# A change to a kernel

A Trainium2 kernel in Tile. Each change is traced through the code before it is run; then its result is given, and at the end why.

## The inputs

From the reference program:

~~~python
D_MODEL = 1024
BATCH = 1
SEQ = 2048
DEPTH = 1
N_META = 16
D_SSM = D_MODEL // 2
D_POOL = D_MODEL - D_SSM
SSM_GROUP = 16
SSM_GROUPS = D_SSM // SSM_GROUP
SSM_STATE = 64
POOL_WINDOWS = (2, 4, 8, 16)
POOL_GROUPS = len(POOL_WINDOWS)
POOL_GROUP_DIM = D_POOL // POOL_GROUPS
D_FF = ((8 * D_MODEL // 3 + 255) // 256) * 256
STEP_MIN = 1e-3
STEP_MAX = 1e-1
EPS = 1e-6
_first_inputs = first_inputs
_narrow_inputs = first_inputs
CHUNK = 64
D_MIX = D_MODEL
D_ATT = D_MIX // 2
N_ATT_HEADS = 8
ATT_HEAD_DIM = D_ATT // N_ATT_HEADS
LEFT_CHUNKS = 8
BAND = (LEFT_CHUNKS + 1) * CHUNK
REL_CLIP = 128
D_GLA_V = D_MIX - D_ATT
N_GLA_HEADS = 4
D_GLA_K = D_GLA_V // 2
GLA_HEAD_K = D_GLA_K // N_GLA_HEADS
GLA_HEAD_V = D_GLA_V // N_GLA_HEADS
GLA_LOW_RANK = 16
GLA_TAU = 16.0
D_PLE = 256
LN_EPS = 1e-5
RMS_EPS = 1e-6
DEEPNORM_ALPHA = (2.0 * DEPTH) ** 0.25
DEEPNORM_BETA = (8.0 * DEPTH) ** -0.25
D_IN_PROJ = 4 * D_ATT + 2 * D_GLA_K + 2 * D_GLA_V + GLA_LOW_RANK
def setup_inputs(seed=0):
    out = dict(first_inputs(seed))
    for name, value in second_inputs(seed + 1).items():
        if name != "x":
            out[name + "_2"] = value
    return out
def setup_inputs(seed=0):
    import zlib
    import numpy as np
    out = dict(_drawn_inputs(seed))
    spreads = {}
    factors = {}
    for name, (base, spread) in spreads.items():
        noise = np.random.default_rng([zlib.crc32(name.encode()), seed]).standard_normal(out[name].shape)
        drawn = base * np.exp(spread * noise) if base else spread * noise
        out[name] = __import__('jax').numpy.asarray(drawn.astype(out[name].dtype))
    for name, factor in factors.items():
        out[name] = (out[name] * factor).astype(out[name].dtype)
    return out
~~~

## The kernel

This version passes the check below. Parts that the changes do not touch are left out, as marked.

~~~python
from contextlib import ExitStack
import concourse.bass as bass
import concourse.tile as tile
from concourse import mybir
F32 = mybir.dt.float32
F32R = mybir.dt.float32r
I32 = mybir.dt.int32
AF = mybir.ActivationFunctionType
ALU = mybir.AluOpType
PSUM = bass.MemoryType.PSUM
D = 1024
KT = 8
# ... lines 13 to 15 left out
BLOCKS = ((0, 272), (272, 384), (656, 384), (1040, 384), (1424, 384), (1808, 256))
NBLK = len(BLOCKS)
NB = 384
T = 8
NCH = L // T
NCR = S // T
# ... lines 22 to 24 left out
NFF = 22
EPS = 1e-6
# ... lines 27 to 30 left out
class Build:
# ... lines 32 to 37 left out
    def ts(self, o, x, s1, op0, s2=None, op1=None, eng=None):
        kw = {} if op1 is None else {"op1": op1}
        (eng or self.dve).tensor_scalar(out=o, in0=x, scalar1=s1, scalar2=s2, op0=op0, **kw)
    def stt(self, o, x, s, y, op0, op1):
        return self.dve.scalar_tensor_tensor(out=o, in0=x, scalar=s, in1=y, op0=op0, op1=op1)
    def fn(self, o, x, func, **kw):
        return self.act.activation(out=o, in_=x, func=func, **kw)
    def load(self, o, i):
        self.nc.sync.dma_start(out=o, in_=i)
    def store(self, o, i):
        self.nc.scalar.dma_start(out=o, in_=i)
    def rstd(self, p, ps, n, scale, eps, name, bufs=1, keep=None):
        v = (keep or p).tile([128, n], F32, tag=name, name=name, bufs=bufs)
        self.ts(v, ps, scale, ALU.mult, eps, ALU.add)
        return self.rsqrt(p, v, n)
    def rsqrt(self, p, v, n):
        y = p.tile([128, n], F32, tag="rs_y", name="rs_y")
        self.fn(y, v, AF.Abs_reciprocal_sqrt)
        t = p.tile([128, n], F32, tag="rs_t", name="rs_t")
        self.tt(t, y, y, ALU.mult)
        self.stt(t, t, -0.5, v, ALU.mult, ALU.mult)
        self.stt(v, t, 1.5, y, ALU.add, ALU.mult)
        return v
    def load_raw(self, wp, src, shape, keep=None, eng=None):
        if keep is not None and keep is self.fin:
            raw = keep.tile(shape, F32, tag=f"wr{shape[1]}", name="wr", bufs=1)
        else:
            raw = wp.tile(shape, F32, tag="wr", name="wr", bufs=2)
        self.load(raw, src)
        return raw, wp, shape, keep, eng
    def split_w(self, raw, wp, shape, keep=None, eng=None):
# ... lines 69 to 74 left out
        bufs, n = wp.bufs, ""
# ... lines 76 to 83 left out
        hi = p.tile(shape, F32R, tag="wh" + n, name="wh", bufs=bufs)
        self.fn(hi, raw, AF.Copy)
        lo = p.tile(shape, F32R, tag="wl" + n, name="wl", bufs=bufs)
        self.tt(lo, raw, hi.bitcast(F32), ALU.subtract, eng=eng or self.pool)
# ... lines 88 to 90 left out
    def weights(self, stage):
        a, sh = self.a, [128, KT, 128]
        if stage == "out":
            for _ in range(3):
                for m in range(8):
                    yield a["w_out"][m], sh, None, None if m % 2 else self.dve
            return
        for _ in range(2):
            for j in range(NFF):
                yield a["w_down"][j], sh, None, None
        if stage == "down0":
            return
        for _ in range(2):
            for src, n in (("w_av", 256), ("w_in_2", 16), ("w_gv", 264), ("w_in_2", 20)):
                if src == "w_in_2":
                    for m in range(n - 16 and 16, n):
                        yield a[src][m], sh, None, None
                else:
                    for i in range(4):
                        yield a[src][i // 2, i % 2], [128, 4, n], None, None
        def gate(m, keep=None):
            yield a["w_ple_gate_2"][m], sh, keep, self.dve if m % 2 else None
            yield a["w_ple_2"][m], [128, 2, 128], keep, self.dve
        for b in range(4):
            for m in range(8):
                yield a["w_out_2"][m], sh, None, self.dve if m % 2 else None
                if b == 3 and m >= 3:
                    yield from gate(m, self.fin)
            for m in range(8 if b < 3 else 3):
                yield from gate(m)
    def get_w(self, ahead=1):
        def more():
            d = next(self.w_all, None)
            if d is not None:
                self.w_raw.append(self.load_raw(self.wp, *d))
            return bool(self.w_raw)
        while len(self.w_next) < 1 + ahead and (self.w_raw or more()):
            self.w_next.append(self.split_w(*self.w_raw.pop(0)))
        if not self.w_raw:
            more()
        return self.w_next.pop(0)
    def mm3(self, ps, hi, lo, xh, xl, first=True, last=True):
# ... lines 133 to 167 left out
    def phase_mix(self):
# ... lines 169 to 180 left out
        with ExitStack() as ctx:
            sp = self.sp = ctx.enter_context(tc.tile_pool(name="ssm", bufs=1))
            psx = self.psx = ctx.enter_context(tc.tile_pool(name="psx", bufs=2, space=PSUM))
            xp = ctx.enter_context(tc.tile_pool(name="xa", bufs=1, side="right"))
            wp = self.wpa = ctx.enter_context(tc.tile_pool(name="wpa", bufs=4, side="right"))
            psa = ctx.enter_context(tc.tile_pool(name="psa", bufs=4, space=PSUM, side="right"))
            self.rq = xp.tile([128, 16], F32, name="rq")
            self.rt = xp.tile([128, 17], F32, name="rt")
            self.dve.memset(self.rt, 1.0)
            with tc.tile_pool(name="sst", bufs=1) as self.st_:
                ws = []
                for b in range(NBLK):
# ... lines 193 to 200 left out
                    for m in range(4):
                        us.append(self.mix_u(b, m, ws[m], xh, xl, xp, psa))
                        next(us[m], None)
                        if m == 1:
                            self.mix_rstd(b, psa)
                            for u in us:
                                next(u, None)
# ... lines 208 to 213 left out
            self.sr = ctx.enter_context(tc.tile_pool(name="ssr", bufs=2))
            self.ssm_stat_setup()
            gen, self.ssm_n = self.ssm_all(), 0
            ws = [self.load_w(wp, a["w_in_v"][q], [128, KT, 128], eng=self.dve if q % 2 else None) for q in range(4)]
            todo, n, prev = [], 0, None
            for b in range(NBLK):
                xh, xl = self.mix_load(b, xp)
                for i, c in self.tiles_of(b):
                    vt = self.mix_v(i, c, ws, xh, xl, xp, psa)
                    if prev is not None:
                        todo.append(self.mix_pool(i, vt, prev, xp, psa))
                        if len(todo) > 1:
                            next(todo[-2], None)
                        if len(todo) > 2:
                            next(todo[-3], None)
                        if len(todo) > 3:
# ... lines 230 to 236 stand in the diff
                    next(t, None)
                todo.pop(0)
            for _ in gen:
                pass
            self.ssm_rstd()
    def tiles_of(self, b):
        t0, n = BLOCKS[b]
        out, c = [], 0
        if b == 0:
            out.append((0, slice(0, NMETA)))
            c = NMETA
        while c < n:
            out.append((1 + (t0 + c - NMETA) // 128, slice(c, c + 128)))
            c += 128
        return out
    def mix_bands(self, xp):
# ... lines 253 to 260 left out
        for m, w in enumerate(WINDOWS):
# ... lines 262 to 275 left out
        self.same = self.sr.tile([128, T, 16], F32, name="same", bufs=1)
# ... lines 277 to 282 left out
        ps = self.psx.tile([128, NCR], F32, tag="y", name="yst")
        self.pe.matmul(ps, lhsT=self.same.rearrange("p a b -> p (a b)"), rhs=self.yacc, start=True, stop=True)
# ... lines 285 to 298 left out
    def mix_load(self, b, xp):
        a, g1 = self.a, self.vec["norm1_g"]
        t0, n = BLOCKS[b]
        xv = a["x"].rearrange("(k p) t -> p k t", p=128)
        his, los = [], []
        for q in range(4):
            raw = xp.tile([128, 2, NB], F32, tag="xraw", name="xraw", bufs=3)[:, :, 0:n]
# ... lines 306 to 316 left out
    def mix_square(self, b, xp):
        t0 = BLOCKS[b][0]
# ... lines 319 to 324 left out
    def mix_rstd(self, b, psa):
        tiles = self.tiles_of(b)
        t0, n = BLOCKS[b]
# ... lines 328 to 331 left out
        ps = psa.tile([128, NB], F32, tag="acc", name="r1_ps")
# ... lines 333 to 338 left out
    def mix_u(self, b, m, w, xh, xl, xp, psa):
        hi, lo = w
        t0, n = BLOCKS[b]
        ps = psa.tile([128, NB], F32, tag="acc", name="acc")[:, 0:n]
# ... lines 343 to 351 left out
    def mix_v(self, i, c, ws, xh, xl, xp, psa):
        n = c.stop - c.start
        ps = psa.tile([128, 512], F32, tag="acc", name="acc")
        for k in range(KT):
# ... lines 356 to 359 left out
            self.pe.matmul(ps[0:n], lhsT=xl[k][:, c], rhs=hi, start=False, stop=(k == KT - 1))
# ... lines 361 to 363 left out
    def mix_pool(self, i, vt, prev, xp, psa):
        ps = psa.tile([128, 4, 128], F32, tag="acc", name="band_ps")
        for m in range(4):
            cs = slice(m * 128, m * 128 + 128)
# ... lines 368 to 370 left out
        pt = xp.tile([128, 4, 128], F32, tag="vp", name="vp", bufs=3)
        self.fn(pt, ps, AF.Copy)
        yield
        ps2 = psa.tile([128, 4, 128], F32, tag="acc", name="pw_ps")
# ... lines 375 to 378 left out
        t0 = (i - 1) * 128
        self.store(self.yp_d[:, t0:t0 + 128].rearrange("(m p) t -> p m t", p=128), yt)
        sq = self.wpa.tile([128, KT, 128], F32, tag="wr", name="vsq", bufs=2)[:, 0:4]
        self.fn(sq, yt, AF.Square)
# ... lines 383 to 395 stand in the diff
        def pt(name, shape=None):
            return sp.tile(shape or [128, G], F32, name=name)
        def tmp(name, shape=None, bufs=1):
            return self.st_.tile(shape or [128, G], F32, tag="tmp_" + name, name="tmp_" + name, bufs=bufs)
# ... lines 400 to 406 left out
        def exp_exact(o, x):
            k, r, p = tmp("k"), tmp("r"), tmp("p")
            ts(r, x, -87.0, ALU.max, 88.0, ALU.min)
            ts(k, r, 1.4426950408889634, ALU.mult, MAGIC, ALU.add)
            ts(k, k, MAGIC, ALU.subtract)
            stt(r, k, -0.693359375, r, ALU.mult, ALU.add)
            stt(r, k, 2.12194440e-4, r, ALU.mult, ALU.add)
            ts(p, r, 1.0 / 5040.0, ALU.mult)
            for c in (1.0 / 720.0, 1.0 / 120.0, 1.0 / 24.0, 1.0 / 6.0, 0.5, 1.0):
                stt(p, p, c, r, ALU.add, ALU.mult)
            ki = self.st_.tile([128, G], I32, tag="tmp_ki", name="tmp_ki")
            ts(k, k, 127.0, ALU.add, 8388608.0, ALU.mult)
            self.dve.tensor_copy(out=ki, in_=k)
            stt(o, p, 1.0, ki.bitcast(F32), ALU.add, ALU.mult)
# ... lines 421 to 510 left out
        for _ in range(3):
# ... lines 512 to 566 left out
    def sl(self, name, shape, bufs=2):
        return self.sp.tile(shape, F32, tag=name, name=name, bufs=bufs)
    def ssm_build(self, bt):
        psx, a, tl = self.psx, self.a, self.sl
# ... lines 571 to 588 left out
        ps = psx.tile([128, GB, 128], F32, tag="y", name="m1t_ps")
# ... lines 590 to 593 left out
        ps = psx.tile([16, GB, 128], F32, tag="y", name="k_ps")
# ... lines 595 to 625 left out
    def ssm_run(self, bt):
        psx, tt, pool = self.psx, self.tt, self.pool
        def tl(name, shape, bufs=2):
            return self.sr.tile(shape, F32, tag=name, name=name, bufs=bufs)
# ... lines 630 to 635 left out
        for g in range(GB):
# ... lines 637 to 663 left out
            sq = self.yacc if gi == 0 else tl("th", [128, NCR])
            self.fn(sq, YO[:, g], AF.Square)
            if gi:
                tt(self.yacc, self.yacc, sq, ALU.add, eng=pool)
            self.ssm_n += 1
            yield True
        self.store(self.by_group(self.ys_d, bt), YO)
    def split(self, o_hi, o_lo, x, eng=None):
        self.fn(o_hi, x, AF.Copy)
        self.tt(o_lo, x, o_hi.bitcast(F32), ALU.subtract, eng=eng or self.pool)
    def add_sq(self, s, x, first, eng=None):
        if first:
            self.fn(s, x, AF.Square)
            return
        t = self.tmp("sq", 2)
        self.fn(t, x, AF.Square)
        self.tt(s, s, t, ALU.add, eng=eng or self.pool)
    def total(self, s, psp=None, tag="st", bufs=1):
        if psp is None and self.ffn:
            tag, bufs = "ps", 8
        ps = (psp or self.ps).tile([128, 512], F32, tag=tag, name="st", bufs=bufs)
        hi = self.tp.tile([128, 512], F32R, tag="sq", name="sq", bufs=2)
        self.tot_n += 1
        lo = self.tp.tile([128, 512], F32R, tag="rr" if self.fp is not None and self.tot_n % 2 else "rs_t", name="sl")
        self.fn(hi, s, AF.Copy)
        self.tt(lo, s, hi.bitcast(F32), ALU.subtract)
        self.pe.matmul(ps, lhsT=self.ones_r, rhs=hi, start=True, stop=False)
        self.pe.matmul(ps, lhsT=self.ones_r, rhs=lo, start=False, stop=True)
        return ps
# ... lines 693 to 699 stand in the diff
            self.tp = ctx.enter_context(tc.tile_pool(name="tmp", bufs=1, side="right"))
            self.wp = ctx.enter_context(tc.tile_pool(name="wring", bufs=2, side="right"))
            self.xr = [x0, ctx.enter_context(tc.tile_pool(name="xring1", bufs=20, side="right"))]
            self.x_n = 0
            self.g2s = self.tp.tile([128, 4], F32, name="g2s")
            self.ts(self.g2s, self.vec["ssm_norm_g"], 0.5, ALU.mult)
            self.hb = self.tp.tile([128, KT], F32, name="hb")
            self.ts(self.hb, self.vec["b_ple_gate_2"], 0.5, ALU.mult)
            self.r2, self.acc = {}, {}
            self.w_all, self.w_raw, self.w_next = self.weights("out"), [], []
            with tc.tile_pool(name="ffn", bufs=1) as self.fp:
                self.xr.append(self.fp)
                with tc.tile_pool(name="psf", bufs=8, space=PSUM) as self.ps:
                    self.ffn = True
                    self.w_next.append(self.get_w(0))
                    self.xm = {b: [None] * KT for b in range(4)}
                    for part in (1, 0):
                        ins = [self.mix_in(b, part) for b in (0, 1)]
                        self.bg = ins
                        self.run_bg()
                        if part:
                            start = self.mix_start()
                    self.bg = [self.mix_in(b, part) for b in (2, 3) for part in (1, 0)]
# ... lines 723 to 730 stand in the diff
                        self.gu_half(half)
                        self.run_bg()
                        if half == 0:
                            self.bias_table()
                            self.bg = [self.gu_in(1)]
                        else:
# ... lines 737 to 749 stand in the diff
            self.ps_p = ctx.enter_context(tc.tile_pool(name="psp", bufs=2, space=PSUM))
            self.ps_v = ctx.enter_context(tc.tile_pool(name="psv", bufs=2, space=PSUM))
            with tc.tile_pool(name="att", bufs=1) as self.ap_, tc.tile_pool(name="gla", bufs=1) as self.gp, \
                    tc.tile_pool(name="pss", bufs=1, space=PSUM) as self.ps_s, \
                    tc.tile_pool(name="pst", bufs=2, space=PSUM) as self.ps_t:
# ... lines 755 to 773 left out
            with tc.tile_pool(name="fin", bufs=1) as self.fin, tc.tile_pool(name="psn", bufs=2, space=PSUM) as self.ps_n:
                self.out_block(3, xin)
    def x1(self, name, at=None):
# ... lines 777 to 784 left out
    def xtile(self, at=None):
        return self.x1("xh", at), self.x1("xl", at)
    def tmp(self, tag, bufs=1, name=None):
        return self.tp.tile([128, 512], F32, tag=tag, name=name or tag, bufs=bufs)
    def bg_step(self, n=1):
        while n and self.bg:
            if next(self.bg[0], None) is None:
                self.bg.pop(0)
            else:
                n -= 1
# ... lines 795 to 800 left out
    def mix_in(self, b, part):
        t0 = b * 512
# ... lines 803 to 809 left out
        for k in range(4):
            x = self.xtile()
            raw, f = self.tmp("raw", 4), self.tmp("t", 2)
            if part:
                self.load(raw, self.yp_d[k * 128:(k + 1) * 128, t0:t0 + 512])
                self.stt(f, raw, self.vec["pool_norm_g"][:, k:k + 1], r, ALU.mult, ALU.mult)
            else:
                self.load(by_t(raw), self.ys_d[k, :, :, t0 // T:t0 // T + 64].rearrange("t p c -> p t c"))
                self.stt(by_c(f), raw.rearrange("p (t c) -> p c t", t=T), self.g2s[:, k:k + 1],
# ... lines 819 to 823 left out
    def mix_mm(self, ps, w, b, part):
        ks = range(4 * part, 4 * part + 4)
        x = self.xm[b]
        self.mm3(ps, [w[0][:, k] for k in ks], [w[1][:, k] for k in ks], [x[k][0] for k in ks], [x[k][1] for k in ks],
                 first=part == 1, last=part == 0)
    def mix_ps(self):
        return self.ps.tile([128, 512], F32, tag="ps", name="mo", bufs=8)
    def mix_start(self):
        out = []
        for m in range(2):
            w = self.get_w(0 if m else 1)
            pss = [self.mix_ps() for _ in range(2)]
            for i in range(2):
# ... lines 837 to 845 stand in the diff
                for part in (1, 0)[m < len(start):]:
                    self.mix_mm(pss[i], w, b, part)
                c = slice(b * 512, b * 512 + 512)
                xr, h = self.tmp("raw", 4), self.tmp("t", 2)
                self.load(xr, a["x"][m * 128:(m + 1) * 128, NMETA + c.start:NMETA + c.stop])
# ... lines 851 to 863 stand in the diff
            t = self.fp.tile([128, 512], F32, tag="ls", name="r2", bufs=3)
            self.load(t, self.r2_d[2 * half + i:2 * half + i + 1].to_broadcast([128, 512]))
            r.append(t)
        self.xg = {p: [] for p in (1, 2, 6, 5, 7, 3, 4)}
        g = self.vec["norm2_g"]
        for k in range(4):
            x = {p: self.xtile() for p in self.xg}
            four = []
            for kk, i in ((k, 0), (k, 1), (k + 4, 0), (k + 4, 1)):
                t0 = half * 1024 + i * 512
                f = self.tmp("raw", 4)
                self.load(f, self.h1_d[kk * 128:(kk + 1) * 128, t0:t0 + 512])
                self.stt(f, f, g[:, kk:kk + 1], r[i], ALU.mult, ALU.mult)
                four.append(f)
            b11, b12, b21, b22 = four
            t1 = self.tmp("t", 2)
            self.tt(t1, b12, b11, ALU.subtract)
            self.halves(x[1], b11)
            self.halves(x[2], b21)
            self.tt(b11, b22, t1, ALU.subtract)
            self.halves(x[6], b11, self.pool)
            self.halves(x[5], t1)
            self.tt(b12, b22, b12, ALU.subtract)
            self.halves(x[7], b12)
            self.halves(x[3], b22, self.pool)
            self.tt(b21, b21, b11, ALU.subtract)
            self.halves(x[4], b21)
# ... lines 891 to 906 stand in the diff
            w[p] = (h[:, lo4], l_[:, lo4])
# ... lines 908 to 913 stand in the diff
        self.tt(s2, ru[:, hi4], ru[:, lo4], ALU.subtract)
        th = self.fp.tile([128, 4, 128], F32R, tag="wth", name="wth", bufs=1)
        tl = self.fp.tile([128, 4, 128], F32R, tag="wtl", name="wtl", bufs=1)
        self.halves((th, tl), s2)
        put(6, None, th, tl)
        self.tt(rg[:, lo4], rg[:, lo4], s2, ALU.add)
        self.tt(rg[:, hi4], rg[:, hi4], s2, ALU.subtract)
        yield 1
        sh = self.fp.tile([128, KT, 128], F32R, tag="wsh", name="wsh", bufs=1)
        sl = self.fp.tile([128, KT, 128], F32R, tag="wsl", name="wsl", bufs=1)
        self.halves((sh, sl), rg)
        put(5, 3, sh, sl)
        yield 1
# ... lines 927 to 935 stand in the diff
            x = self.xg[p]
            ks = range(4)
            for k in ks:
                for n, (l_, r_) in enumerate(((hi, 0), (hi, 1), (lo, 0))):
                    self.pe.matmul(ps, lhsT=l_[:, k], rhs=x[k][r_], start=(first and k == n == 0),
                                   stop=(k == 3 and n == 2), skip_group_check=True)
        def bank(name):
            return self.ps.tile([128, 512], F32, tag="ps", name=name, bufs=8)
        def gated(g):
            th = self.tmp("raw", 4)
            self.fn(th, g, AF.Tanh, scale=0.5)
# ... lines 947 to 953 stand in the diff
            w = self.gw
            nw = self.gu_w(j + 1) if j + 1 < NFF else iter(())
            pa, pb = bank("pa"), bank("pb")
            product(pa, 1, True, False)
            s1 = self.tmp("t", 2)
            self.fn(s1, pa, AF.Copy)
            product(pb, 2, True, True)
# ... lines 961 to 966 stand in the diff
            pc = bank("pc")
            product(pc, 5, True, False)
            p5 = self.tmp("raw", 4)
            self.fn(p5, pc, AF.Copy)
            next(nw, None)
            product(pa, 7, False, False)
            self.tt(p5, pa, p5, ALU.add)
            product(pc, 3, False, True)
# ... lines 975 to 1027 stand in the diff
        for i in range(2):
            xs = []
            for k in range(KT):
                n = 20 + i * 16 + 2 * k
                xs += self.load_x(self.h2_d, slice(i * 512, i * 512 + 512), k + 1, k, int(n % 36 >= 16))
                yield 1
            self.xs1.append(xs)
    def norm(self, b):
# ... lines 1036 to 1069 stand in the diff
        self.tt(sr, r, r, ALU.mult)
        self.tt(sr, sr, pv, ALU.mult)
# ... lines 1072 to 1085 stand in the diff
    def pump(self, n=1.0):
        self.credit = min(self.credit + n * self.rate, 3.0)
        while self.credit >= 1 and self.fill and self.fill[0][0] <= self.stage:
            self.credit -= 1
            self.advance()
    def advance(self):
        if next(self.fill[0][1], None) is None:
            self.fill.pop(0)
    def drain(self, block):
        while self.fill and not {("a", block), ("g", block)} <= self.made:
            self.advance()
    def both(self, x, nx, y, ny):
        c = 0
        while nx or ny:
            c += ny
            if nx and next(x, None) is None:
# ... lines 1102 to 1104 left out
            while c >= nx and ny:
                c -= nx
                if next(y, None) is None:
# ... lines 1108 to 1112 left out
    def mmp(self, ps, w, x):
        hi, lo = w
        for k in range(0, KT, 4):
            ks = range(k, k + 4)
            self.mm3(ps, [hi[:, j] for j in ks], [lo[:, j] for j in ks], [x[j][0] for j in ks], [x[j][1] for j in ks],
                     first=k == 0, last=k == 4)
            self.pump(0.5)
    def load_x(self, src, cols, n=KT, k0=0, at=None):
        xs = []
        for k in range(k0, n):
            raw = self.tmp("raw", 4)
            self.load(raw, src[k * 128:(k + 1) * 128, cols])
            x = self.xtile(at)
            self.fn(x[0], raw, AF.Copy)
            self.tt(x[1], raw, x[0].bitcast(F32), ALU.subtract)
            xs.append(x)
# ... lines 1129 to 1134 stand in the diff
            return self.slot([128, 512], F32, "ev")
        return self.tmp("s", 2) if self.ev_n % 4 < 2 else self.tmp("t", 2)
    def proj_half(self, half, part, xs):
        a = self.a
        t0 = half * 1024
        def tokens(src, n, done):
# ... lines 1141 to 1147 stand in the diff
                        whi, wlo = ws[k // 4]
                        xh, xl = x[k][0][:, c], x[k][1][:, c]
                        self.pe.matmul(pt, lhsT=xh, rhs=whi[:, k % 4], start=(k == 0), stop=False)
                        self.pe.matmul(pt, lhsT=xh, rhs=wlo[:, k % 4], start=False, stop=False)
                        self.pe.matmul(pt, lhsT=xl, rhs=whi[:, k % 4], start=False, stop=(k == KT - 1))
                    self.pump(0.5)
                    done(cb, t0 + t * 128, pt)
                    if half == part == 0:
                        self.bg_step()
        def put_v(cb, t, pt):
            o = self.evac().bitcast(F32R).rearrange("p (j e x d) -> p j e x d", j=2, e=2, x=2)
            pv = pt.rearrange("p (j e d) -> p j e d", j=2, e=2)
            for e in range(2):
                self.fn(o[:, :, e, e], pv[:, :, e], AF.Copy)
            for e in range(2):
                self.tt(o[:, :, e, 1 - e], pv[:, :, e], o[:, :, e, e].bitcast(F32), ALU.subtract)
            self.store(self.vh_d[t:t + 128, cb * 512:(cb + 1) * 512], o.rearrange("p j e x d -> p (j e x d)").bitcast(F32))
        def put_gv(cb, t, pt):
# ... lines 1166 to 1170 left out
            self.store(self.gv_d[t:t + 128, cb * 264:(cb + 1) * 264], o)
        if part == 0:
            tokens(a["w_av"], 256, put_v)
        for dst, tiles, scale in ((("q", 4, -0.125), ("k", 4, 1.0)),
                                  (("ag_d", 4, 1.0), ("gq_d", 2, 0.125), ("gk_d", 2, 1.0), ("gg_d", 4, 1.0)))[part]:
            if dst == "gg_d":
                tokens(a["w_gv"], 264, put_gv)
# ... lines 1178 to 1184 stand in the diff
                        hi, lo = (self.evac().bitcast(F32R) for _ in range(2))
                        self.fn(hi, pt, AF.Copy, scale=scale)
                        self.stt(lo, pt, scale, hi.bitcast(F32), ALU.mult, ALU.subtract)
                        self.store(getattr(self, dst + "h_d")[r, c], hi.bitcast(F32))
                        self.store(getattr(self, dst + "l_d")[r, c], lo.bitcast(F32))
                        if half == part == 0:
                            self.bg_step()
# ... lines 1192 to 1195 left out
                    else:
                        self.ts(o, pt, scale, ALU.mult)
                    self.store(getattr(self, dst)[r, c], o)
    def bias_table(self):
        for h in range(8):
            e = self.fp.tile([128, KT, 128], F32, tag="wru", name="e", bufs=2).rearrange("p a b -> p (a b)")
            self.load(e[:, 511:768], self.a["rel_rev"][:, h])
            self.ts(e[:, 511:768], e[:, 511:768], -1.0, ALU.mult)
            self.dve.tensor_copy(out=e[:, 0:511], in_=e[:, 511:512].to_broadcast([128, 511]))
            self.store(self.eb_d[:, h * 768:(h + 1) * 768], e[:, 0:768])
# ... lines 1206 to 1208 left out
        for pt in self.PT:
            self.pool.memset(pt[0].bitcast(F32)[:, 3], 0.0)
            self.pool.memset(pt[2].bitcast(F32)[:, 0], 0.0)
    def att_block(self, nb):
        p = self.ap_
        prev = None
        for pr in range(4):
            ao = p.tile([128, 512], F32, tag="ao", name="ao", bufs=2)
            for e in range(2):
                h = 2 * pr + e
                bias = p.tile([128, 640], F32, tag="bias", name="bias", bufs=2)
# ... lines 1220 to 1280 left out
    def att_turn(self, cur, ch):
# ... lines 1282 to 1286 left out
        tp = self.ps_t.tile([128, 4, 128], F32, tag="t", name="tp")
# ... lines 1288 to 1293 left out
    def att_out(self, cur):
        e, nb, i2, kt0, VH, ao, blocks, pr = cur
        p = self.ap_
        pv = self.ps_v.tile([128, 256], F32, tag="v", name="pv")
# ... lines 1298 to 1306 left out
        tmp = self.tmp("sq", 2)[:, 0:256]
# ... lines 1308 to 1387 left out
        self.fn(az, z, AF.Abs, bias=b)
        self.ts(mn, z, b, ALU.add, 0.0, ALU.min)
        self.fn(az, az, AF.Exp, scale=-1.0)
        self.fn(az, az, AF.Ln, bias=self.ones[:, 0:1])
# ... lines 1392 to 1395 left out
        self.fn(eL, Lc, AF.Exp, scale=1.0 / 16)
        self.fn(en, Lc, AF.Exp, scale=-1.0 / 16)
# ... lines 1398 to 1400 left out
        self.fn(ed, ed, AF.Exp, scale=1.0 / 16)
# ... lines 1402 to 1414 left out
        tt(kp, k, eL, ALU.mult, eng=self.pool)
        tt(ed, k, ed, ALU.mult, eng=self.pool)
        return en, kp, ed, dec, gv, tl("O", [128, 2, 256])
    def gla_inner(self, u, pr):
        kn, kp, kd, dec, gv, O = u
        cs = slice(pr * 128, pr * 128 + 128)
        tp = self.ps_t.tile([128, 2, 64], F32, tag="t", name="ktps")
# ... lines 1422 to 1425 left out
        at, kt = self.attm[pr % 2], self.ktp[pr % 2]
# ... lines 1427 to 1437 left out
        at, kt = x
# ... lines 1439 to 1460 left out
    def gla_norm(self, u, nb, hp):
        O = u[5]
        c0 = slice(nb * 256, (nb + 1) * 256)
        sq = self.tmp("sq", 2)
        self.fn(sq, O.rearrange("p a b -> p (a b)"), AF.Square)
        ps = self.total(sq, self.ps_v, "v", 2)
        rr = self.rstd(self.tp, ps, 512, 1.0 / 128, EPS, "rr")
# ... lines 1468 to 1471 left out
        self.fn(gt, gg, AF.Tanh, scale=0.5)
# ... lines 1473 to 1484 left out
    def out_block(self, b, xin, nxt=None):
        a, vec = self.a, self.vec
# ... lines 1487 to 1489 left out
        rr, xin, kept = [], None, []
# ... lines 1491 to 1533 left out
        pt = self.ps_p.tile([128, n], F32, tag="p", name="pg")
# ... lines 1535 to 1540 left out
        self.last = ia, self.stt(r, th, 0.5, r, ALU.mult, ALU.add)
    def last_gates(self, c, rr, pp, ws):
        N = 256
        norms = []
        tiles = [self.x1("res", 0).bitcast(F32) for _ in range(KT)]
        for m in range(3):
            self.out_gate(m, self.get_w(), self.get_w(), rr, pp, tiles[m], slice(0, 512))
        for part in range(2):
            cs = slice(part * N, part * N + N)
            res = [t[:, cs] for t in tiles]
            sz = self.fin.tile([128, N], F32, tag="sz", name="sz", bufs=1)
# ... lines 1552 to 1565 left out
        for _ in range(2):
            next(norms[1], None)
    def last_norm(self, cols, h, pm, N, last):
        vec, p = self.vec, self.fin
        mz = p.tile([128, N], F32, tag="mz", name="mz", bufs=1)
        self.ts(mz, pm, 1.0 / D, ALU.mult)
        pv = self.ps_n.tile([128, N], F32, tag="v", name="pv", bufs=2)
        for k in range(KT):
            self.tt(h[k], h[k], mz, ALU.subtract, eng=self.pool if k % 3 == 2 else self.dve)
            sq = p.tile([128, N], F32, tag="sq", name="sq", bufs=3)
            self.fn(sq, h[k], AF.Square)
            if not last and k < 7:
                if k:
                    self.tt(sv, sq0 if k == 1 else sv, sq, ALU.add, eng=self.pool)
                else:
                    sq0, sv = sq, p.tile([128, N], F32, tag="sv", name="sv", bufs=1)
# ... lines 1582 to 1592 left out
    def out_norm(self, b, h):
        vec = self.vec
        sz = self.tmp("s", 2)
# ... lines 1596 to 1598 left out
        ps = self.total(sz, self.ps_v, "v", 2)
        mz, sv = self.tmp("s", 2), self.tmp("s", 2)
# ... lines 1601 to 1605 left out
        ps = self.total(sv, self.ps_v, "v", 2)
# ... lines 1607 to 1612 left out
def layouts(i):
# ... lines 1614 to 1621 left out
    def w(m):
        K,N=m.shape
# ... lines 1624 to 1669 left out
~~~

## The check

Each version is built for the chip and then run in the instruction-level simulator with its race detector on. The run must end, and the outputs must be finite and agree with the reference within bounds. A version can fail by a data race, a semaphore race, a deadlock, NaN or inf, wrong values, a read of memory that it has not written, or a refusal by the build. The simulator fills memory that was never written with NaN and refuses most reads of bytes that still belong to an earlier tile. Tile gives a tile its slot at its first write; tiles of one tag take their slots in the order in which the code first writes them, while other ready work may be reordered; a deadlock over slots is found when the kernel is built. The race detector takes semaphore waits and drains, with what follows from them, as order. Queue order serves between TensorE's matmuls and transposes, except in the row-tile case below; on another engine it does not order a compute instruction's write after an earlier compute instruction's read, whatever the distance. It also counts as data races, when nothing orders them, two engines on one PSUM bank and 32-partition quadrant, reads included; two matmuls from different row tiles of one tiling mode into one bank and quadrant; and two Pool instructions in which different Q7 cores both read or both write the same 16 partitions, the cores being counted from each operand's start partition. A wait on an engine's compute instruction covers its earlier compute instructions. Most reads of SBUF or PSUM bytes last written under another tensor's name are refused, padding included.

## Change 1, to the kernel above

~~~diff
--- before.py
+++ after.py
@@ -230,7 +230,7 @@
                             next(todo.pop(0), None)
                     prev = vt
                     n += 1
-                    while n * 32 >= self.ssm_n * 17 and next(gen, None):
+                    while n * 27 >= self.ssm_n * 17 and next(gen, None):
                         pass
             while todo:
                 for t in todo:
@@ -383,13 +383,13 @@
         for n in (2, 1):
             self.tt(sq[:, 0:n], sq[:, 0:n], sq[:, n:2 * n], ALU.add, eng=self.pool)
         yield
-        ps3 = self.psx.tile([128, 1], F32, tag="y", name="vst")
+        ps3 = psa.tile([128, 1], F32, tag="acc", name="vst")
         self.pe.matmul(ps3, lhsT=sq[:, 0], rhs=self.ones[:, 0:1], start=True, stop=True)
         self.ts(self.rq[:, i - 1:i], ps3, 1.0 / 512.0, ALU.mult, EPS, ALU.add)
-        if i % 4 == 0:
-            v = self.rq[:, i - 4:i]
-            self.rsqrt(self.sr, v, 4)
-            self.store(self.ryp_d[:, t0 - 384:t0 + 128].rearrange("o (i p) -> p (o i)", p=128), v)
+        if i % 8 == 0:
+            v = self.rq[:, i - 8:i]
+            self.rsqrt(self.sr, v, 8)
+            self.store(self.ryp_d[:, t0 - 896:t0 + 128].rearrange("o (i p) -> p (o i)", p=128), v)
     def ssm_params(self):
         sp, a = self.sp, self.a
         tt, ts, stt = self.tt, self.ts, self.stt
@@ -693,7 +693,7 @@
     def phase_main(self):
         tc = self.tc
         self.tot_n, self.credit, self.rate, self.fill, self.todo, self.ev_n = 0, 0.0, 0.0, [], [], 0
-        self.bg, self.ffn, self.slot_n = [], False, 0
+        self.bg, self.ffn, self.slot_n, self.r2_todo = [], False, 0, []
         self.fp = self.fin = None
         with ExitStack() as ctx:
             x0 = ctx.enter_context(tc.tile_pool(name="xring0", bufs=16, side="right"))
@@ -723,8 +723,8 @@
                     self.mix_out((0, 1), start)
                     self.run_bg()
                     self.bg = [self.gu_in(0)]
-                    self.mix_out((2,), steps=1)
-                    self.mix_out((3,), steps=1, last=True)
+                    self.mix_out((2,), steps=(4,))
+                    self.mix_out((3,), steps=(3,), last=True)
                     self.run_bg()
                     for half in range(2):
                         self.bg = [self.norm(0), self.norm(1)] if half else []
@@ -737,13 +737,11 @@
                             self.bg = [self.proj_in_steps()]
                         self.down(half)
                         self.run_bg()
-                    self.ffn = False
-                with tc.tile_pool(name="psp0", bufs=4, space=PSUM) as self.ps_p, \
-                        tc.tile_pool(name="pst0", bufs=2, space=PSUM) as self.ps:
                     self.bg = [self.norm(2), self.norm(3)]
                     xs = self.xs1
                     self.proj_half(0, 0, xs)
                     self.run_bg()
+                    self.ffn = False
                 self.xr.pop()
             self.fp = None
             self.w2 = ctx.enter_context(tc.tile_pool(name="w2", bufs=1))
@@ -837,9 +835,10 @@
                 self.mix_mm(pss[i], w, i, 1)
             out.append((w, pss))
         return out
-    def mix_out(self, bs, start=(), steps=8, last=False):
+    def mix_out(self, bs, start=(), steps=range(8), last=False):
         a = self.a
-        ss = [self.fp.tile([128, 512], F32, tag="nh", name="ss", bufs=2) for _ in bs]
+        before, self.r2_todo = self.r2_todo, []
+        ss = [self.fp.tile([128, 512], F32, tag="hid" if bs[0] else "st2", name="ss", bufs=2) for _ in bs]
         for m in range(8):
             w, pss = start[m] if m < len(start) else (self.get_w(), [self.mix_ps() for _ in bs])
             for i, b in enumerate(bs):
@@ -851,13 +850,19 @@
                 self.tt(h, pss[i], xr, ALU.add)
                 self.store(self.h1_d[m * 128:(m + 1) * 128, c], h)
                 self.add_sq(ss[i], h, m == 0)
-            if (m or not start) and m < steps:
+            if m == 2:
+                for x in before:
+                    self.mix_r2(*x)
+            if (m or not start) and m in steps:
                 self.bg_step()
+        self.r2_todo = list(zip(bs, ss))
         if last:
             self.gu_prime()
-        for i, b in enumerate(bs):
-            r = self.rstd(self.tp, self.total(ss[i]), 512, 1.0 / D, EPS, "rr")
-            self.store(self.r2_d[b:b + 1], r[0:1])
+            for _ in self.gw_steps:
+                pass
+    def mix_r2(self, b, ss):
+        r = self.rstd(self.tp, self.total(ss), 512, 1.0 / D, EPS, "rr")
+        self.store(self.r2_d[b:b + 1], r[0:1])
     def gu_in(self, half):
         r = []
         for i in range(2):
@@ -891,16 +896,15 @@
             for p in x:
                 self.xg[p].append(x[p])
             yield 1
-    def gu_raw(self, j):
-        g = self.wp.tile([128, KT, 128], F32, tag="wr", name="wr", bufs=2)
-        u = self.fp.tile([128, KT, 128], F32, tag="wru", name="wru", bufs=2)
-        self.load(g, self.a["w_gate"][j])
-        self.load(u, self.a["w_up"][j])
-        return g, u
+    def gu_load(self, j, up):
+        if up:
+            t = self.fp.tile([128, KT, 128], F32, tag="wru", name="wru", bufs=2)
+        else:
+            t = self.wp.tile([128, KT, 128], F32, tag="wr", name="wr", bufs=2)
+        self.load(t, self.a["w_up" if up else "w_gate"][j])
+        return t
     def gu_w(self, j):
-        rg, ru = self.gu_raws.pop(0)
-        if j + 1 < NFF:
-            self.gu_raws.append(self.gu_raw(j + 1))
+        rg, ru = self.gu_raws
         w = self.gw = {}
         lo4, hi4 = slice(0, 4), slice(4, 8)
         def put(p, q, h, l_):
@@ -908,6 +912,11 @@
             if q:
                 w[q] = (h[:, hi4], l_[:, hi4])
         put(1, 2, *self.split_in(rg, self.wp, [128, KT, 128], 2, "", None))
+        yield 1
+        if ru is None:
+            ru = self.gu_load(j, True)
+        if j + 1 < NFF:
+            self.gu_raws = [self.gu_load(j + 1, up) for up in (False, True)]
         self.tt(ru[:, lo4], rg[:, lo4], ru[:, lo4], ALU.subtract, eng=self.pool)
         yield 1
         s2 = self.tmp("sq", 2).rearrange("p (a b) -> p a b", a=4)
@@ -927,9 +936,9 @@
         put(7, 4, *self.split_in(ru, self.wp, [128, KT, 128], 2, "", None))
         yield 1
     def gu_prime(self):
-        self.gu_raws = [self.gu_raw(0)]
-        for _ in self.gu_w(0):
-            pass
+        self.gu_raws = [self.gu_load(0, False), None]
+        self.gw_steps = self.gu_w(0)
+        next(self.gw_steps)
     def gu_half(self, half):
         def product(ps, p, first, last):
             hi, lo = w[p]
@@ -947,7 +956,7 @@
             self.stt(th, th, 1.0, g, ALU.add, ALU.mult)
             return th
         def put(i, h):
-            x = self.fp.tile([128, 2, 512], F32R, tag="hid", name="hid", bufs=3)
+            x = self.fp.tile([128, 2, 512], F32R, tag="hid", name="hid", bufs=2)
             self.split(x[:, 0], x[:, 1], h)
             self.store(self.hid_d[2 * half + i, j], x.bitcast(F32))
         for j in range(NFF):
@@ -961,6 +970,13 @@
             self.tt(s1, pb, s1, ALU.add)
             h0 = gated(s1)
             next(nw, None)
+            next(nw, None)
+            if j == NFF - 1:
+                self.w_all = self.weights(f"down{half}")
+                self.w_next.append(self.get_w(0))
+                self.down_start(half)
+                self.fetch()
+                self.fetch()
             product(pa, 6, False, False)
             s2 = self.tmp("t", 2)
             self.fn(s2, pa, AF.Copy)
@@ -975,53 +991,80 @@
             self.tt(s2, pc, s2, ALU.add)
             h1 = gated(s2)
             next(nw, None)
+            if j == NFF - 1:
+                self.fetch()
+                self.fetch()
             self.tt(h1, h1, p5, ALU.mult)
             put(1, h1)
-            self.bg_step()
+            if j == 0 and self.r2_todo:
+                self.mix_r2(*self.r2_todo.pop())
+            if j % 2:
+                self.bg_step()
             product(pa, 4, False, True)
             self.tt(h0, pa, h0, ALU.mult)
             put(0, h0)
             next(nw, None)
             self.bg_step()
-            if j == NFF - 1:
-                self.w_all = self.weights(f"down{half}")
-                self.w_next.append(self.get_w(0))
     def slot(self, shape, dt, name):
-        tag, bufs = (("hid", 3), ("wru", 2), ("wsh", 1), ("hid", 3), ("wru", 2), ("wsl", 1), ("hid", 3))[self.slot_n % 7]
+        tag, bufs = (("wru", 2), ("wru", 2), ("wsh", 1), ("wsl", 1), ("hid", 2), ("hid", 2))[self.slot_n % 6]
         self.slot_n += 1
         return self.fp.tile(shape, dt, tag=tag, name=name, bufs=bufs)
+    def down_start(self, half):
+        self.order = []
+        for b in (2 * half, 2 * half + 1):
+            self.order += [(b, j, None) for j in range(NFF)] + [(b, None, q) for q in range(4)]
+        self.got = []
+    def fetch(self):
+        if self.order:
+            b, j, q = self.order.pop(0)
+            if q is None:
+                x = self.slot([128, 2, 512], F32R, "hin")
+                self.load(x.bitcast(F32), self.hid_d[b, j])
+            else:
+                x = self.slot([128, 2, 512], F32, "h1")
+                self.load(x, self.pair(self.h1_d, b, q))
+            self.got.append(x)
+    def pair(self, d, b, q):
+        return d[q * 256:(q + 1) * 256, b * 512:(b + 1) * 512].rearrange("(k p) t -> p k t", p=128)
     def down(self, half):
-        order = [(i, j) for i in range(2) for j in range(NFF)]
-        hid = []
-        def fetch():
-            if order:
-                i, j = order.pop(0)
-                x = self.slot([128, 2, 512], F32R, "hin")
-                self.load(x.bitcast(F32), self.hid_d[2 * half + i, j])
-                hid.append(x)
-        for _ in range(5):
-            fetch()
+        gf = self.vec["final_norm_g"]
+        self.fetch()
+        self.stats = []
         for i in range(2):
             b = 2 * half + i
-            c = slice(b * 512, b * 512 + 512)
             pss = []
             for j in range(NFF):
-                fetch()
-                x = hid.pop(0)
+                x = self.got.pop(0)
                 hi, lo = self.get_w()
                 for m in range(KT):
                     if j == 0:
                         pss.append(self.ps.tile([128, 512], F32, tag="ps", name="dn", bufs=8))
                     self.mm3(pss[m], [hi[:, m]], [lo[:, m]], [x[:, 0]], [x[:, 1]], first=j == 0, last=j == NFF - 1)
+                self.fetch()
                 if (j % 5 == 2) if half == 0 else i:
                     self.bg_step()
             if i and half == 0:
                 self.gu_prime()
-            for m in range(KT):
-                h = self.tmp("raw", 4)
-                self.load(h, self.h1_d[m * 128:(m + 1) * 128, c])
-                self.stt(h, pss[m], 0.5, h, ALU.mult, ALU.add)
-                self.store(self.h3_d[m * 128:(m + 1) * 128, c], h)
+            if i:
+                sq, sz = (self.fp.tile([128, 512], F32, tag="st2", name="st2", bufs=2) for _ in range(2))
+            else:
+                sq, sz = self.tmp("s", 2), self.tmp("s", 2)
+            for q in range(4):
+                x = self.got.pop(0)
+                for e in range(2):
+                    m = 2 * q + e
+                    self.stt(x[:, e], pss[m], 0.5, x[:, e], ALU.mult, ALU.add)
+                    self.add_sq(sq, x[:, e], m == 0)
+                    if m:
+                        self.stt(sz, x[:, e], gf[:, m:m + 1], sz, ALU.mult, ALU.add)
+                    else:
+                        self.ts(sz, x[:, e], gf[:, 0:1], ALU.mult)
+                self.store(self.pair(self.h3_d, b, q), x)
+                self.fetch()
+            self.stats.append((sq, sz))
+        if half == 0:
+            for _ in self.gw_steps:
+                pass
     def proj_in_steps(self):
         self.ffn, self.x_n, self.xs1 = False, 20, []
         self.ffn = True
@@ -1036,34 +1079,28 @@
         vec = self.vec
         gf = vec["final_norm_g"]
         c = slice(b * 512, b * 512 + 512)
-        def tile(k):
-            t = self.fp.tile([128, 512], F32, tag="nh", name="nh", bufs=2)
-            self.load(t, self.h3_d[k * 128:(k + 1) * 128, c])
-            return t
-        sq, sz = self.tmp("s", 2), self.tmp("s", 2)
-        for k in range(KT):
-            h = tile(k)
-            self.add_sq(sq, h, k == 0)
-            if k:
-                self.stt(sz, h, gf[:, k:k + 1], sz, ALU.mult, ALU.add)
-            else:
-                self.ts(sz, h, gf[:, 0:1], ALU.mult)
-            if k % 2:
-                yield 1
-        yield 1
-        yield 1
+        sq, sz = self.stats[b % 2]
+        def tiles(k):
+            out = []
+            for i in range(k, min(k + 2, KT)):
+                t = self.fp.tile([128, 512], F32, tag="nh", name="nh", bufs=2)
+                self.load(t, self.h3_d[i * 128:(i + 1) * 128, c])
+                out.append((i, t))
+            return out
         mt = self.fp.tile([128, 512], F32, tag="ls", name="mt", bufs=3)
         self.ts(mt, self.total(sz), 1.0 / D, ALU.mult)
         r = self.rstd(self.tp, self.total(sq), 512, 1.0 / D, EPS, "ls", 3, self.fp)
+        ts = tiles(0)
         yield 1
         sv = self.tmp("s", 2)
-        for k in range(KT):
-            z = tile(k)
-            self.stt(z, z, gf[:, k:k + 1], mt, ALU.mult, ALU.subtract)
-            self.add_sq(sv, z, k == 0)
-            if k % 2:
-                yield 1
-        yield 1
+        for k in range(0, KT, 2):
+            for i, z in ts:
+                self.stt(z, z, gf[:, i:i + 1], mt, ALU.mult, ALU.subtract)
+                self.add_sq(sv, z, i == 0)
+                self.store(self.h3_d[i * 128:(i + 1) * 128, c], z)
+            ts = tiles(k + 2)
+            yield 1
+        ts = tiles(0)
         yield 1
         pv = self.total(sv)
         sr = self.tmp("s", 2)
@@ -1072,14 +1109,13 @@
         s = self.rstd(self.tp, sr, 512, 1.0 / D, LN_EPS, "ls", 3, self.fp)
         self.tt(s, s, r, ALU.mult)
         yield 1
-        for k in range(KT):
-            z = tile(k)
-            self.stt(z, z, gf[:, k:k + 1], mt, ALU.mult, ALU.subtract)
-            self.stt(z, z, vec["ln_in_g_2"][:, k:k + 1], s, ALU.mult, ALU.mult)
-            self.fn(z, z, AF.Identity, bias=vec["ln_in_b_2"][:, k:k + 1])
-            self.store(self.h2_d[k * 128:(k + 1) * 128, c], z)
-            if k % 2:
-                yield 1
+        for k in range(0, KT, 2):
+            for i, z in ts:
+                self.stt(z, z, vec["ln_in_g_2"][:, i:i + 1], s, ALU.mult, ALU.mult)
+                self.fn(z, z, AF.Identity, bias=vec["ln_in_b_2"][:, i:i + 1])
+                self.store(self.h2_d[i * 128:(i + 1) * 128, c], z)
+            ts = tiles(k + 2)
+            yield 1
     def step(self):
         for g in self.todo.pop(0) if self.todo else ():
             next(g, None)
@@ -1129,6 +1165,10 @@
         return xs
     def proj_in(self, half):
         return [self.load_x(self.h2_d, slice(half * 1024 + i * 512, half * 1024 + i * 512 + 512)) for i in range(2)]
+    def bank(self, n, name):
+        if self.ffn:
+            return self.ps.tile([128, 512], F32, tag="ps", name=name, bufs=8)[:, 0:n]
+        return self.ps_p.tile([128, n], F32, tag="p", name=name)
     def evac(self):
         self.ev_n += 1
         if self.fp is not None:
@@ -1141,7 +1181,7 @@
             for cb in range(2):
                 ws = [self.get_w(), self.get_w(0)]
                 for t in range(8):
-                    pt = self.ps_p.tile([128, n], F32, tag="p", name="pv")
+                    pt = self.bank(n, "pv")
                     x = xs[t // 4]
                     c = slice((t % 4) * 128, (t % 4) * 128 + 128)
                     for k in range(KT):
@@ -1178,7 +1218,7 @@
             for m in range(tiles):
                 w = self.get_w()
                 for i in range(2):
-                    pt = self.ps_p.tile([128, 512], F32, tag="p", name="pt")
+                    pt = self.bank(512, "pt")
                     self.mmp(pt, w, xs[i])
                     r, c = slice(m * 128, m * 128 + 128), slice(t0 + i * 512, t0 + i * 512 + 512)
                     if dst in "qk":
~~~

### Trace

1. Inventory of hunks.
 - `phase_mix`: pacing factor 32 becomes 27.
 - `mix_pool`: `vst` moves from `psx` tag "y" to `psa` tag "acc"; the rsqrt and store cover 8 columns instead of 4.
 - `phase_main`: adds `r2_todo`, `steps` become tuples, `proj_half(0, 0, xs)` runs inside pool `psf` with `ffn` still True.
 - `mix_out`: `ss` moves from "nh" to "st2"/"hid", and the rstd moves to `mix_r2`, called later.
 - `gu_load`/`gu_w`/`gu_prime`: one more yield, later loads.
 - `gu_half`: "hid" goes from 3 to 2 bufs, and two early plus two late `fetch` calls come at j=21.
 - `slot`: 6 entries. `down`: fetch order includes h1, stores h3 in pairs, computes statistics.
 - `norm`: takes `self.stats`, stores z into `h3_d`, reloads it.
 - `bank`: PSUM choice by `ffn`.

2. Pacing. Whatever the `while` leaves is finished by `for _ in gen`. No data depends on the factor.

3. `mix_pool` indices. At i=8, `rq[:, 0:8]` and t0=896 give columns 0:1024; at i=16, `rq[:, 8:16]` and t0=1920 give 1024:2048. There are 16 full tiles, so everything is stored. Is column i-1 written in order? The oldest generator in `todo` is always furthest on, so columns 0..6 precede i=8. `rs_y` grows from 16 to 32 bytes. `vst` takes a whole "acc" bank of the four, read at once by `self.ts(self.rq...)`, and waits on nothing held by a later tile.

4. r2 order. `mix_out((0, 1))` leaves todo [(0),(1)]. `mix_out((2,))` runs both `mix_r2` at m=2, and `bg_step` first starts `gu_in(0)` at m=4, which loads `r2_d` rows 0 and 1: written before read. `mix_out((3,))` does row 2 at m=2. Row 3 waits until `if j == 0 and self.r2_todo` in `gu_half(0)`; `gu_in(1)` starts only in `down(0)`. Closed.

5. `ss` slots. "hid" order is ss2, ss3, put(1) of j=0, put(0). put(1) takes ss2's slot, whose reader ran in `mix_out((3,))`. `mix_r2` of ss3 stands before `put(0, h0)`, so ss3's slot is free for it. The "st2" pair of blocks 0 and 1 is consumed before `down(0)` writes that tag.

6. `gu_w` steps. There are now five yields, and `gu_half` calls `next(nw, None)` five times: twice after h0, then after p5, after h1, after put(0). Products 1 and 2 of j precede the first step of j+1, which refills "wh". Loads of j+2 come in the second step, when rg(j) and ru(j) are fully split, so two "wr" and two "wru" slots suffice. In the prime, `ru is None` leads to `gu_load(j, True)` before `ru` is read.

7. Half 0, j=21. slot_n is 0: fetches 0 and 1 take both "wru" slots; 2 and 3 take "wsh" and "wsl". ru(21) was split during j=20; products 5 and 3 stand before the second pair of fetches. Then `bias_table` writes eight `e` tiles of tag "wru". Does that lock? e0 waits until hin0 is released, that is until the matmuls of `down` j=0. Those need hin0, weights and "ps" banks, none of which comes from `e`. Other ready work may go ahead, so j=0 and j=1 run, the `e` tiles follow, then hin6 in "wru". Trips j=2..5 use wsh, wsl, hid, hid. No cycle.

8. Count of `down`. Order length is 2*(22+4)=52; five are fetched before trip 0 and one after each consumption, so at most six live in six slots. After half 0, slot_n is 52, and 52 % 6 = 4.

9. Half 1, j=21, therefore starts at "hid", "hid", then "wru", "wru". Does this starve the puts? Both hid slots go to hin X and Y, and `put(1, h1)` and `put(0, h0)` come later in the tag. put(1) waits for X, freed by `down(1)` j=0. Those matmuls need eight banks: pa's last reader `self.tt(h0, pa, h0, ALU.mult)` stands before put(0) and needs no hid slot; pb and pc are read by DVE and ACT; norm totals need "sq", "rr", "rs_t", "s", "ls", "nh". Weights need "wh", freed after products 2 and 4. h0 and h1 hold "raw", which `down` itself no longer uses. So X is released, P1 lands, Y, P0. `hid_d[2, 21]` and `hid_d[3, 21]` are loaded much later (fetches 21 and 47), after those stores. The next "hid" fetch comes after j=1 and is read at j=6. No cycle.

10. End of `down(0)`. `gu_prime` only splits rg(0) into "wh"; the last fetches 48..51 sit in wru, wru, wsh, wsl and are stored before `for _ in self.gw_steps`, which then rewrites those tags. That order closes it.

11. Values of `down`. `pair` maps row q*256+e*128+p to x[p, e], and `pss[2q+e]` is added with 0.5. sq and sz are begun at m=0 by `add_sq(..., m == 0)` and `self.ts(sz...)`. Statistics for i=0 live in both "s" slots, for i=1 in "st2". `norm(0)` reads its pair by `total` before writing `sv`; `norm(1)` reads "st2". `self.stats = []` in `down(1)` comes after `run_bg` finished both. norm(2) and norm(3) likewise: with `fp` set, `evac` goes to `self.slot`, so no "s" tile comes between.

12. `norm`. Pass one stores z=h*gf-mt to `h3_d`; `tiles(0)` after the loop reloads it, and the last pass multiplies by `ln_in_g_2` and s, the old formula. `tiles(8)` is empty. Each nh pair is stored before the next pair is loaded; the `h3_d` dependence runs through the same tensor ranges, which Tile tracks. "ls" holds mt, r, s: three slots.

13. `bank`. The slice `[:, 0:256]` starts at a bank; readers are ACT and DVE, legal for PSUM. With `ffn` True, `total` takes the same tag of eight banks, and each use is brief. Two live tiles never share a bank, so the collision that the Trainium skill's PSUM page describes does not arise between them. `ffn` turns False before part 1, where `ps_p` exists.

14. Space. "hid" loses 4096 bytes; "st2" adds 2*2048 bytes. Net zero. Parts of `split_w`, and how `x1` uses `ffn`, are left out.

15. Weighing: no fault followed to the end. The riskiest new access is the half 1 fetch into both "hid" slots ahead of the last puts; it closes because the readers of X and Y in `down` j=0 and j=1 depend on nothing the puts produce. Forecast: the version should build, end and agree.

Verdict before the run: it passes the check (chance of passing: 80 in 100).

### Result

The version passed the check. It also gave the right result on a Trainium2 chip.

## Why change 1 passed

A near version deadlocked:

~~~text
DeadlockException: Deadlock detected!
Tile wru_6183 (needed by I-6184, InstDMACopy from kernel.py::46) is waiting for a slot of tag 'wru' (without tag= or offset=, a tile's tag is its name) of pool 'ffn' (bufs=2); all of that tag's slots are held by wru_6032, wru_6036.
Tile ss_5270 (needed by I-5307, InstActivation from kernel.py::44) is waiting for a slot of tag 'hid' of pool 'ffn' (bufs=2); all of that tag's slots are held by ss_4618, ss_4619.
[cut]
~~~

From that version to this one:

~~~diff
--- before.py
+++ after.py
@@ -839,5 +839,5 @@
         a = self.a
         before, self.r2_todo = self.r2_todo, []
-        ss = [self.fp.tile([128, 512], F32, tag="hid", name="ss", bufs=2) for _ in bs]
+        ss = [self.fp.tile([128, 512], F32, tag="hid" if bs[0] else "st2", name="ss", bufs=2) for _ in bs]
         for m in range(8):
             w, pss = start[m] if m < len(start) else (self.get_w(), [self.mix_ps() for _ in bs])
~~~

The easiest place to break is the sum of squares for block 2. `mix_out((2,))` first writes its `ss` at m=0, through `self.add_sq(ss[i], h, m == 0)`. The sums of blocks 0 and 1 are read only when `if m == 2:` calls `mix_r2`.

The line that keeps this safe is `tag="hid" if bs[0] else "st2"`. Blocks 0 and 1 take the two "st2" slots, and blocks 2 and 3 are the first two users of "hid", so neither waits for an earlier sum to be released.

The near version put all four sums in "hid" with two slots. Its message shows that: `ss_5270`, wanted by an InstActivation, waits while `ss_4618` and `ss_4619` hold both. Those are likely the sums of blocks 0 and 1.

Waiting alone makes no cycle. It likely closes through "sq": the m=1 and m=2 squares occupy both slots until `self.tt(s, s, t, ...)` adds them to the missing sum. The `hi` tile in `total`, also tag "sq" with two slots, must follow them, yet `total` is what releases the old sums. The message is cut and does not print that link. The waiting `wru_6183` is likely downstream. The deciding rule, first writes of one tag in code order, comes from the check's text.

The trace in hindsight. Step 5 decided the case: it put ss2 and ss3 first in "hid" and blocks 0 and 1 in "st2", which is the arrangement that holds. It checked only later users of those slots, though. It did not ask what happens if ss2 must wait until m=2, nor follow the two "sq" slots into `total`, so the real risk closed by placement rather than by argument.

The pass settles the doubts of steps 7 and 9 about "wru" and "hid" at j=21 for this build. Step 14 noted that `split_w` and `x1` are partly left out, and step 3's order of generators rests partly on unprinted lines; the chip run also gave the right result.

To carry over. When a reduction over a tile is deferred into the next block's loop, check that the next block's accumulator has a free slot before that reduction, and follow the scratch tags that the deferred reduction shares with the accumulation.
